# A change to a kernel

A Trainium2 kernel in raw Bass. Each change is traced through the code before it is run; then its result is given, and at the end why.

## The inputs

From the reference program:

~~~python
D_MODEL = 1024
BATCH = 1
SEQ = 256
DEPTH = 1
EPS = 1e-6
GDN_HEADS = 4
GDN_DK = 128
GDN_DV = 128
CONV_K = 4
CHUNK = 64
SWA_HEADS = 8
SWA_DH = 64
DILATED_BRANCHES = ((128, 1), (512, 4), (2048, 16))
SWA_BLOCK = 128
REL_BUCKETS = 32
REL_MAX_DIST = 2048
N_EXPERTS = 32
TOP_K = 4
D_FF = D_MODEL
SWIGLU_LIMIT = 7.0
SWIGLU_ALPHA = 1.702
MOE_BLOCK = 256
IN_WIDTHS = (GDN_HEADS * GDN_DK, GDN_HEADS * GDN_DK, GDN_HEADS * GDN_DV, GDN_HEADS * GDN_DV,
             GDN_HEADS, GDN_HEADS, SWA_HEADS * SWA_DH, SWA_HEADS * SWA_DH, SWA_HEADS * SWA_DH)
IN_DIM = sum(IN_WIDTHS)
CONV_DIM = 2 * GDN_HEADS * GDN_DK + GDN_HEADS * GDN_DV
MIX_WIDTH = GDN_HEADS * GDN_DV + SWA_HEADS * SWA_DH
kernel_name = 'hymba_gdn_dilated_swa_moe'
_drawn_inputs = setup_inputs
def setup_inputs(seed: int = 0) -> dict:
    key = jax.random.key(seed)
    ks = jax.random.split(key, 18)
    f32 = jnp.float32
    L = DEPTH
    nrm = jax.random.normal
    dt = jnp.exp(jax.random.uniform(ks[5], (L, GDN_HEADS), f32, math.log(1e-3), math.log(1e-1)))
    return {
        'x': nrm(ks[0], (BATCH, SEQ, D_MODEL), f32),
        'norm1_w': 1.0 + 0.05 * nrm(ks[1], (L, D_MODEL), f32),
        'w_in': nrm(ks[2], (L, D_MODEL, IN_DIM), f32) * D_MODEL ** -0.5,
        'conv_w': nrm(ks[3], (L, CONV_K, CONV_DIM), f32) * CONV_K ** -0.5,
        'a_log': jnp.log(jax.random.uniform(ks[4], (L, GDN_HEADS), f32, 1.0, 16.0)),
        'dt_bias': dt + jnp.log(-jnp.expm1(-dt)),
        'gdn_norm_w': 1.0 + 0.05 * nrm(ks[6], (L, GDN_DV), f32),
        'q_norm_w': 1.0 + 0.05 * nrm(ks[7], (L, SWA_DH), f32),
        'k_norm_w': 1.0 + 0.05 * nrm(ks[8], (L, SWA_DH), f32),
        'rel_bias': 0.5 * nrm(ks[9], (REL_BUCKETS, SWA_HEADS), f32),
        'w_out': nrm(ks[10], (L, MIX_WIDTH, D_MODEL), f32) * MIX_WIDTH ** -0.5,
        'norm2_w': 1.0 + 0.05 * nrm(ks[11], (L, D_MODEL), f32),
        'w_router': nrm(ks[12], (L, D_MODEL, N_EXPERTS), f32) * D_MODEL ** -0.5,
        'b_router': 0.01 * nrm(ks[13], (L, N_EXPERTS), f32),
        'w_gate_up': nrm(ks[14], (L, N_EXPERTS, D_MODEL, 2 * D_FF), f32) * D_MODEL ** -0.5,
        'b_gate_up': 0.01 * nrm(ks[15], (L, N_EXPERTS, 2 * D_FF), f32),
        'w_down': nrm(ks[16], (L, N_EXPERTS, D_FF, D_MODEL), f32) * D_FF ** -0.5,
        'b_down': 0.01 * nrm(ks[17], (L, N_EXPERTS, D_MODEL), f32),
    }
def setup_inputs(seed=0):
    import zlib
    import numpy as np
    out = dict(_drawn_inputs(seed))
    spreads = {}
    factors = {'k_norm_w': 4.171, 'b_gate_up': 8.0, 'b_down': 8.0}
    for name, (base, spread) in spreads.items():
        noise = np.random.default_rng([zlib.crc32(name.encode()), seed]).standard_normal(out[name].shape)
        drawn = base * np.exp(spread * noise) if base else spread * noise
        out[name] = __import__('jax').numpy.asarray(drawn.astype(out[name].dtype))
    for name, factor in factors.items():
        out[name] = (out[name] * factor).astype(out[name].dtype)
    return out
~~~

## The kernel

This version passes the check below. Parts that the changes do not touch are left out, as marked.

~~~python
import math
from contextlib import ExitStack
import concourse.bass as bass
import numpy as np
from concourse import mybir
ALU = mybir.AluOpType
ACT = mybir.ActivationFunctionType
AX_X = mybir.AxisListType.X
F32 = mybir.dt.float32
I32 = mybir.dt.int32
U32 = mybir.dt.uint32
P = 128
EPS = 1e-6
HG, DK = 4, 128
# ... lines 15 to 18 left out
N_EXP, TOP_K = 32, 4
LIMIT, ALPHA = 7.0, 1.702
SLOTS = 64
MASKED = -1e30
ABSENT = 1024.0
def distance_table(seq):
# ... lines 25 to 30 left out
    held = sum(((dist % dil == 0) & (dist <= window)).astype(np.int32) for window, dil in BRANCHES)
    held = np.where(dist < 0, 0, held)
    table = np.zeros((REL_BUCKETS + 1, seq + P), np.float32)
    table[bucket, np.arange(seq + P)] = 1.0
# ... lines 35 to 54 stand in the diff
        if kind == "gdn":
            n += s in stages
            out[t, s] = n
    return out
# ... lines 59 to 67 stand in the diff
    def mark(self, ins):
        ins.then_inc(self.sem, 1)
        self.n += 1
    def step(self, ins):
        self.mark(ins)
        self.eng.wait_ge(self.sem, self.n)
def hybrid_layer(nc, x, norm1_w, w_in, conv_w, a_log, dt_bias, gdn_norm_w, q_norm_w, k_norm_w,
                 rel_bias, w_out, norm2_w, w_router, b_router, w_gate_up, b_gate_up, w_down,
                 b_down, dist_table, out):
    S, D = x.shape[1], x.shape[2]
    T = S // P
    KT = D // P
    C_GDN = 3 * HG * DK
    C_GATE, C_BA = C_GDN, C_GDN + HG * DK
    C_SWA = C_BA + 2 * HG
    MAXB = N_EXP + (S * TOP_K - N_EXP) // SLOTS + 1
    assert T == 2 and D == 1024 and w_in.shape[2] == C_SWA + 3 * HS * DH
    NB_MAX = MAXB - 1
    TW = S + P
    with ExitStack() as ctx:
        def sb(name, shape, dt=F32):
            return ctx.enter_context(nc.sbuf_tensor(name, shape, dt))
        def sem(name):
            return ctx.enter_context(nc.semaphore(name))
# ... lines 92 to 104 left out
        mats = sb("mats", [P, 6, 512])
        ident = sb("ident", [P, P])
        ones = sb("ones", [P, P])
        ucum = sb("ucum", [P, P])
        ustr = sb("ustr", [P, P])
# ... lines 110 to 114 left out
        col = sb("col", [P, 64])
# ... lines 116 to 121 left out
        nrm = sb("nrm", [P, 8, 32])
        rel = sb("rel", [REL_BUCKETS + 1, HS])
        nbl = sb("nbl", [1, 64], I32)
# ... lines 125 to 130 left out
        MAT = [dict(N=mats[:, 3 * t + 0], L=mats[:, 3 * t + 1], A=mats[:, 3 * t + 2],
                    D=zpm[:, 3 * t + 0], E=zpm[:, 3 * t + 1], F=zpm[:, 3 * t + 2],
# ... lines 133 to 137 left out
        wout = ring[:, 8:12, :].rearrange("p s (j n) -> p (s j) n", n=D)
        bgu = bias[0:N_EXP].rearrange("p h s -> p (h s)")
        bdn = gate[0:N_EXP].rearrange("p t d -> p (t d)")
        wr = sc[:, 0, 0:KT * N_EXP].rearrange("p (k e) -> p k e", e=N_EXP)
        cv = conv[:].rearrange("p c s -> p (c s)").rearrange("p (m n) -> p m n", n=512)
        xg, xgT, gt, up, sg, actT = (cv[:, m] for m in range(6))
        qk = qkT[:].rearrange("p a b s -> p (a b s)").rearrange("p (m n) -> p m n", n=512)
        yb = qk[:, 0]
        SGT = qk[:, 1, 0:S]
        SEL = qk[:, 1, S:S + T * SLOTS].rearrange("p (t s) -> p t s", t=T)
        oh_cur = qk[0:N_EXP, 1, S + T * SLOTS:S + T * SLOTS + SLOTS]
        SG = qk[:, 2, 0:T * 2 * SLOTS].rearrange("p (t s) -> p t s", t=T)
        RM = qk[:, 2, 256:256 + T * MAXB].rearrange("p (t b) -> p t b", t=T)
        GB = qk[:, 2, 256 + T * MAXB:256 + 2 * T * MAXB].rearrange("p (t b) -> p t b", t=T)
        r3 = qk[:, 3]
# ... lines 153 to 166 stand in the diff
        fd_dram = nc.dram_tensor("bias_by_distance", [HS, P, TW], F32, kind="Internal").ap()
        ld_x, ld_nw, ld_ba, ld_small, ld_rel = (sem(n) for n in ("ld_x", "ld_nw", "ld_ba", "ld_small", "ld_rel"))
        ld_win = [sem(f"ld_win{i}") for i in range(4)]
        ld_wout, ld_nw2, ld_wr, ld_moe = sem("ld_wout"), sem("ld_nw2"), sem("ld_wr"), sem("ld_moe")
        ld_slot = [sem(f"ld_slot{i}") for i in range(12)]
        st_dist, ld_bias, st_out = sem("st_dist"), sem("ld_bias"), sem("st_out")
        consts, rel_one = sem("consts"), sem("rel_one")
        dve_step, act_step, pool_step = sem("dve_step"), sem("act_step"), sem("pool_step")
        x_sq, xn_ready, xT_psum, xnT_ready = sem("x_sq"), sem("xn_ready"), sem("xT_psum"), sem("xnT_ready")
        dist_psum, dist_ready, cw_ready = (sem(n) for n in ("dist_psum", "dist_ready", "cw_ready"))
        z_psum, z_evac = sem("z_psum"), sem("z_evac")
        dec_dve, dec_act, g_ready, ug_ready = sem("dec_dve"), sem("dec_act"), sem("g_ready"), sem("ug_ready")
        gc_psum, gcrow_psum, gap_ready, e_ready, emask_ready = (
            sem(n) for n in ("gc_psum", "gcrow_psum", "gap_ready", "e_ready", "emask_ready"))
        swa_sq, swa_ss, swa_root, swa_normed = sem("swa_sq"), sem("swa_ss"), sem("swa_root"), sem("swa_normed")
        qkT_psum = sem("qkT_psum")
        pad_ready, conv_ready, silu_ready, gsilu = sem("pad_ready"), sem("conv_ready"), sem("silu_ready"), sem("gsilu")
        l2_sq, l2_psum, l2_root, l2_done = sem("l2_sq"), sem("l2_psum"), sem("l2_root"), sem("l2_done")
        gdn_psum, gdn_dve, gdn_act = sem("gdn_psum"), sem("gdn_dve"), sem("gdn_act")
        s_psum, s_max, p_exp, p_ready, pt_psum, pt_ready, o_psum, o_ready = (
# ... lines 187 to 193 stand in the diff
        wgu_used, wdn_used = sem("wgu_used"), sem("wdn_used")
        g_min, sig_ready, act_ready, actT_psum, actT_ready = (
            sem(n) for n in ("g_min", "sig_ready", "act_ready", "actT_psum", "actT_ready"))
        S_ready, SG_ready, oh_ready, SGT_psum, SGT_ready = (
            sem(n) for n in ("S_ready", "SG_ready", "oh_ready", "SGT_psum", "SGT_ready"))
        zeroed, xg_psum, xg_ready, xgT_psum, xgT_ready, y_ready, acc_done, out_ready = (
            sem(n) for n in ("zeroed", "xg_psum", "xg_ready", "xgT_psum", "xgT_ready", "y_ready", "acc_done", "out_ready"))
# ... lines 201 to 208 left out
        def heads(ap, h=HG):
# ... lines 210 to 226 left out
        def _(sp):
            sp.dma_start(hx[:], x[0].rearrange("(t p) d -> p t d", p=P)).then_inc(ld_x, 16)
            sp.dma_start(nw[:], norm1_w.to_broadcast([P, D])).then_inc(ld_nw, 16)
# ... lines 230 to 248 left out
            sp.dma_start(nw[:], norm2_w.to_broadcast([P, D])).then_inc(ld_nw2, 16)
# ... lines 250 to 252 left out
            sp.dma_start(bgu, b_gate_up[0]).then_inc(ld_moe, 16)
            sp.wait_ge(gdn_dve, DVE_DONE[1, "N"])
            sp.dma_start(bdn, b_down[0]).then_inc(ld_moe, 16)
# ... lines 256 to 273 left out
        def _(pool):
# ... lines 275 to 304 left out
            for t in range(T):
# ... lines 306 to 308 left out
                st.step(pool.tensor_tensor(heads(m["L"]), heads(m["N"]), wide(gd[:, 2, t], P), ALU.mult))
                st.step(pool.tensor_tensor(heads(m["N"]), heads(m["L"]), each_head(m_in[:]), ALU.mult))
                st.step(pool.tensor_tensor(heads(m["L"]), heads(m["L"]), each_head(m_out[:]), ALU.mult))
                em.mark(pool.tensor_tensor(heads(m["A"]), heads(m["A"]), each_head(ucum[:]), ALU.mult))
            l2, sq = Tally(pool, l2_sq), Tally(pool, swa_sq)
            for u in range(4):
# ... lines 315 to 319 left out
                l2.mark(pool.tensor_tensor(sc[:, u % 2], v, v, ALU.mult))
            for u in range(2 * T):
                pool.wait_ge(z_evac, evacuated(u + 7))
                if u < 2:
                    pool.wait_ge(l2_psum, u + 3)
# ... lines 325 to 330 stand in the diff
            act.dma_start(rel[0:REL_BUCKETS, :], rel_bias).then_inc(ld_rel, 16)
            small = [(gd[:, 0, 0], a_log.to_broadcast([P, HG])),
                     (gd[:, 1, 0], dt_bias.to_broadcast([P, HG])),
                     (col[:, 16:17], gdn_norm_w.rearrange("a d -> d a")),
                     (col[0:DH, 17:18], q_norm_w.rearrange("a d -> d a")),
                     (col[DH:P, 17:18], q_norm_w.rearrange("a d -> d a")),
                     (col[0:DH, 18:19], k_norm_w.rearrange("a d -> d a")),
                     (col[DH:P, 18:19], k_norm_w.rearrange("a d -> d a")),
                     (brt[:], b_router.to_broadcast([P, N_EXP]))]
            for dst, src in small:
                act.dma_start(dst, src).then_inc(ld_small, 16)
# ... lines 342 to 345 left out
            for t in range(T):
                st.step(act.activation(xn[:, t, :], hx[:, t, :], ACT.Square, accum_out=nrm[:, 0, t:t + 1]))
# ... lines 348 to 354 left out
            def evac(u):
                act.wait_ge(z_psum, {1: 1, 0: 2}.get(u, u + 1))
# ... lines 357 to 417 left out
            gdn, pe_, pr = Tally(act, gdn_act), Tally(act, p_exp), Tally(act, pt_ready)
            gs, hs, ht, le = (Tally(act, q) for q in (gsilu, h_sq, hnT_ready, lg_exp))
            for kind, a, s in ORDER:
                if kind == "z":
                    evac(a)
                    if a == 14:
                        act.wait_ge(z_evac, z.n)
# ... lines 425 to 431 left out
                elif kind == "gdn":
                    m, X = MAT[a], bank[2 * a]
                    if s == "M":
                        act.wait_ge(gdn_dve, DVE_DONE[a, 12])
                        gdn.mark(act.activation(m["E"], m["D"], ACT.Square))
                    elif s == "N":
                        act.wait_ge(gdn_dve, DVE_DONE[a, "M"])
                        gdn.mark(act.activation(nrm[:, 6, 4 * a:4 * a + 4], nrm[:, 5, 4 * a:4 * a + 4],
                                                ACT.Sqrt, bias=col[:, 0:1], scale=1.0 / DK))
                    elif s in ACT_STAGES:
                        act.wait_ge(gdn_psum, PE_DONE[a, s])
                        dst = {3: "E", 4: "N", 5: "E", 7: "N", 8: "E", 9: "N"}[s]
                        gdn.mark(act.copy(m[dst], X[:]))
                elif kind == "S":
# ... lines 446 to 448 left out
                    for h in range(n):
                        w = 512 // n
                        pe_.mark(act.activation(sc[:, g % 2, h * w:(h + 1) * w], sc[:, g % 2, h * w:(h + 1) * w],
                                                ACT.Exp, bias=nrm[:, 4, 8 * (g % 2) + h:8 * (g % 2) + h + 1],
                                                accum_out=nrm[:, 4, 16 + 8 * (g % 2) + h:17 + 8 * (g % 2) + h]))
                elif kind == "T":
# ... lines 455 to 457 left out
                    pr.mark(act.copy(pt[:, a % 2], bank[7][:]))
                elif kind == "A":
                    act.wait_ge(h_ready, 2 * a + 2)
                    st.step(act.activation(hn[:, a, :], hx[:, a, :], ACT.Square, accum_out=nrm[:, 0, a:a + 1]))
                    hs.mark(act.activation(nrm[:, 1, a:a + 1], nrm[:, 0, a:a + 1], ACT.Sqrt, bias=col[:, 0:1],
                                           scale=1.0 / D))
                elif kind == "L":
                    for q in range(2):
                        act.wait_ge(hT_psum, 2 * a + q + 1)
                        ht.mark(act.copy(hnT[:, 4 * q:4 * q + 4, a * P:(a + 1) * P], heads(bank[2 * a + q][:])))
                elif kind == "G":
# ... lines 469 to 474 stand in the diff
            act.wait_ge(zeroed, 2)
            yr.mark(act.copy(yb[:, 0:1], yb[:, 0:1]))
            act.wait_ge(tab_ready, 4)
            n_blocks = act.value_load(nbl[0:1, MAXB:MAXB + 1], min_val=N_EXP, max_val=NB_MAX)
            with act.Fori(0, n_blocks) as b:
# ... lines 480 to 482 left out
                act.copy(SGT, bank[7][:, 0:S]).then_inc(SGT_ready, 1)
                act.wait_ge(xg_psum, b + 2)
                act.copy(xg, bank[6][:]).then_inc(xg_ready, 1)
                act.wait_ge(wdn_used, 4 * b + 4)
                act.copy(yb, bank[7][:]).then_inc(y_ready, 1)
        @block.vector
        def _(dve):
# ... lines 490 to 505 left out
            dve.wait_ge(z_evac, evacuated(0))
# ... lines 507 to 533 left out
                    dve.tensor_scalar(MAT[t]["N"][:, h * P:(h + 1) * P], row, mine, 0.0, ALU.subtract, ALU.max)
                    last = dve.tensor_scalar(MAT[t]["A"][:, h * P:(h + 1) * P], row, mine, 0.0,
                                             ALU.subtract, ALU.min)
                gp.mark(last)
            cr, l2 = Tally(dve, conv_ready), Tally(dve, l2_done)
            for u in range(1, 7):
                dve.wait_ge(z_evac, evacuated(u))
# ... lines 541 to 543 left out
                for i in range(1, CONV_K):
                    for c in pair:
                        dve.wait_ge(dve_step, st.n - 1)
                        ins = dve.scalar_tensor_tensor(out=conv[:, c, :], in0=zpad[:, c, i:i + S],
                                                       scalar=cw[:, i, c:c + 1], in1=conv[:, c, :],
                                                       op0=ALU.mult, op1=ALU.add)
# ... lines 550 to 553 left out
            for u in range(4):
                dve.wait_ge(l2_root, u + 1)
                c0 = CONV_AT[u + 1]
                v = conv[:, c0:c0 + 2, :].rearrange("p c s -> p (c s)")
                l2.mark(dve.tensor_tensor(v, v, a1m[:, u], ALU.mult))
            dve.wait_ge(dec_act, 5)
            st.step(dve.tensor_tensor(gd[:, 10], gd[:, 2], gd[:, 7], ALU.mult))
# ... lines 561 to 566 stand in the diff
                    if 8 <= a <= 10:
                        u = a - 8
                        dve.wait_ge(swa_sq, u + 1)
                        ss.mark(dve.reduce_sum(nrm[:, 2, 8 * u:8 * u + 8], heads(sc[:, u % 2], HS), AX_X))
                    continue
                if kind == "n":
                    dve.wait_ge(swa_sq, 4)
                    ss.mark(dve.reduce_sum(nrm[:, 2, 24:32], heads(sc[:, 1], HS), AX_X))
                    dve.wait_ge(swa_root, 1)
                    st.step(dve.reciprocal(nrm[:, 3], nrm[:, 3]))
                    for u in range(2 * T):
# ... lines 578 to 584 stand in the diff
                        dve.wait_ge(h_psum, 2 * a + hf + 1)
                        v = hx[:, a, hf * 512:(hf + 1) * 512]
                        hr.mark(dve.tensor_tensor(v, bank[H_BANK[2 * a + hf]][:], v, ALU.add))
                    continue
                if kind == "R":
                    dve.wait_ge(h_sq, a + 1)
                    dve.wait_ge(ld_nw2, 16)
                    st.step(dve.reciprocal(nrm[:, 1, 2 + a:3 + a], nrm[:, 1, a:a + 1]))
                    for hf in range(2):
                        c = slice(hf * 512, (hf + 1) * 512)
                        hnr.mark(dve.scalar_tensor_tensor(out=hn[:, a, c], in0=hx[:, a, c],
                                                          scalar=nrm[:, 1, 2 + a:3 + a], in1=nw[:, c],
                                                          op0=ALU.mult, op1=ALU.mult))
                    continue
                if kind == "G":
                    dve.wait_ge(lg_psum, a + 1)
                    st.step(dve.tensor_tensor(lg[a], bank[2 * a][:, 0:N_EXP], brt[:], ALU.add))
# ... lines 602 to 604 left out
                    lm.mark(dve.tensor_scalar(nrm[:, 7, a:a + 1], top[a][:, 0:1], -1.0, None, ALU.mult))
                    st.step(dve.max_index(iu, top[a], lg[a]))
                    st.step(dve.tensor_copy(fi, iu))
                    st.step(dve.tensor_tensor(picks[a], iota_e[:].unsqueeze(1).to_broadcast([P, TOP_K, N_EXP]),
                                              wide(fi[:, 0:TOP_K], N_EXP), ALU.is_equal))
                    mr.mark(dve.reduce_sum(mask[a], picks[a].rearrange("p j e -> p e j"), AX_X))
                    dve.wait_ge(lg_exp, a + 1)
# ... lines 612 to 618 stand in the diff
                    X, Y, Z = bank[2 * t], bank[2 * t + 1], bank[4]
                    if s in PE_STAGES:
                        dve.wait_ge(gdn_psum, PE_DONE[t, s])
                    if s == 1:
                        dve.wait_ge(emask_ready, t + 1)
                        st.mark(dve.tensor_tensor(m["N"], X[:], m["N"], ALU.mult))
                        st.mark(dve.tensor_tensor(m["L"], X[:], m["L"], ALU.mult))
                        gdn.mark(dve.tensor_tensor(m["A"], Y[:], m["A"], ALU.mult))
                    elif s == 2:
                        st.step(dve.tensor_copy(m["D"], X[:]))
                        st.step(dve.tensor_tensor(heads(m["G"]), heads(m["D"]), each_head(ident[:]), ALU.add))
                        gdn.mark(dve.tensor_tensor(heads(m["H"]), heads(Z[:]), wide(gd[:, 2, t], P), ALU.mult))
                    elif s == 3:
                        gdn.mark(dve.tensor_copy(m["F"], Y[:]))
                    elif s == 4:
                        st.step(dve.tensor_copy(m["D"], Y[:]))
                        gdn.mark(dve.tensor_tensor(m["G"], Z[:], m["G"], ALU.add))
# ... lines 636 to 640 left out
                        gdn.mark(dve.tensor_copy(m["D"], Y[:]))
# ... lines 642 to 658 left out
                            gdn.mark(dve.tensor_copy(m["D"], X[:]))
                        else:
                            st.step(dve.tensor_tensor(heads(m["F"]), heads(Y[:]), wide(gd[:, 7, t], P), ALU.mult))
                            gdn.mark(dve.tensor_tensor(m["D"], X[:], m["F"], ALU.add))
                    elif s == "M":
                        dve.wait_ge(gdn_act, ACT_DONE[t, "M"])
                        gdn.mark(dve.reduce_sum(nrm[:, 5, 4 * t:4 * t + 4], heads(m["E"]), AX_X))
                    elif s == "N":
                        dve.wait_ge(gdn_act, ACT_DONE[t, "N"])
                        dve.wait_ge(gsilu, 1)
                        st.step(dve.reciprocal(nrm[:, 6, 4 * t:4 * t + 4], nrm[:, 6, 4 * t:4 * t + 4]))
                        st.step(dve.tensor_tensor(heads(m["D"]), heads(m["D"]), wide(nrm[:, 6, 4 * t:4 * t + 4], P),
                                                  ALU.mult))
                        gdn.mark(dve.tensor_tensor(m["D"], m["D"], gate[:, t], ALU.mult))
# ... lines 673 to 678 left out
                if kind == "S":
                    dve.wait_ge(s_psum, g + 1)
# ... lines 681 to 683 left out
                    for r in range(2):
# ... lines 685 to 691 left out
                        st.step(dve.tensor_tensor(o_, i_, b_, ALU.add))
                    c0 = 8 * (g % 2)
                    st.step(dve.reduce_max(nrm[:, 4, c0:c0 + n], heads(sc[:, g % 2], n), AX_X))
                    sm.mark(dve.tensor_scalar(nrm[:, 4, c0:c0 + n], nrm[:, 4, c0:c0 + n], -1.0, None, ALU.mult))
                elif kind == "T":
# ... lines 697 to 699 left out
                    st.step(dve.reciprocal(nrm[:, 4, c0:c0 + n], nrm[:, 4, c0:c0 + n]))
                    v = heads(sc[:, g % 2], n)
                    pr.mark(dve.tensor_tensor(v, v, wide(nrm[:, 4, c0:c0 + n], 512 // n), ALU.mult))
                else:
                    dve.wait_ge(o_psum, g + 1)
                    if g >= 2:
                        orr.mark(dve.tensor_copy(mix_swa[:, g - 2, P:2 * P], bank[7][:, 0:P]))
                    else:
                        orr.mark(dve.tensor_copy(mix_swa[:, 2 * g:2 * g + 2, 0:P],
# ... lines 709 to 721 stand in the diff
            for t in range(T):
                ins = dve.tensor_scalar(SEL[:, t, :], slot2[:, 0, :], rm[t][:, 0:1], None, ALU.is_equal)
            ins.then_inc(S_ready, 1)
# ... lines 725 to 732 stand in the diff
                                             op1=ALU.mult))
            rt = Tally(dve, rt_ready)
            rt.step(dve.scalar_tensor_tensor(out=ohr, in0=since, scalar=-float(SLOTS), in1=oh, op0=ALU.mult,
# ... lines 736 to 751 stand in the diff
                for t in range(T):
                    ins = dve.tensor_scalar(SEL[:, t, :], slot2[:, 0, :], RM[:, t, bass.ds(b + 1, 1)], None,
                                            ALU.is_equal)
                ins.then_inc(S_ready, 1)
                for t in range(T):
                    ins = dve.tensor_scalar(SG[:, t, :], slot2[:].rearrange("p a s -> p (a s)"),
                                            RM[:, t, bass.ds(b, 1)], GB[:, t, bass.ds(b, 1)],
                                            ALU.is_equal, ALU.mult)
# ... lines 760 to 765 left out
                dve.scalar_tensor_tensor(out=up, in0=up, scalar=1.0, in1=gt, op0=ALU.add,
                                         op1=ALU.mult).then_inc(dve_step, 1)
# ... lines 768 to 771 left out
                dve.tensor_tensor(up, up, sg, ALU.mult).then_inc(act_ready, 1)
# ... lines 773 to 777 left out
            for t in range(T):
                for hf in range(2):
                    v = hx[:, t, hf * 512:(hf + 1) * 512]
                    ins = dve.tensor_tensor(v, bank[2 * t + hf][:], v, ALU.add)
                ins.then_inc(out_ready, 1)
        @block.tensor
        def _(pe):
            mm, tp = pe.matmul, pe.transpose
            pe.wait_ge(consts, 17)
            xt = Tally(pe, xT_psum)
            for i in range(2 * T):
                t, q = divmod(i, 2)
                pe.wait_ge(xn_ready, t + 1)
                for k in range(4):
                    ins = tp(bank[i][:, k * P:(k + 1) * P], xn[:, t, (4 * q + k) * P:(4 * q + k + 1) * P],
                             ident[:])
                xt.mark(ins)
            z = Tally(pe, z_psum)
            def ring_bank(user):
                i = RING.index(user)
# ... lines 798 to 813 stand in the diff
                        for k in range(KT):
                            ins = mm(dst[:, 8 * t:8 * t + 8], xnT[:, k, t * P:(t + 1) * P], wba[:, k, :],
                                     start=k == 0, stop=k == KT - 1)
                    z.mark(ins)
                    return
                j, half = divmod(u - 1, 2)
# ... lines 820 to 826 stand in the diff
                    for c in range(2):
                        c0 = (2 * half + c) * P
# ... lines 829 to 835 stand in the diff
            pe.wait_ge(rel_one, 1)
            mm(bank[4][0:HS, 0:TW], rel[:], dtab, start=True, stop=True)
            Tally(pe, dist_psum).mark(tp(bank[4][:, TW:TW + CONV_K * 12], cw_rows, ident[0:CONV_K * 12, 0:CONV_K * 12]))
            unit(0)
            unit(2)
            pe.wait_ge(g_ready, T)
            pe.wait_ge(cw_ready, 1)
            for t in range(T):
                mm(bank[4][:, 4 * t:4 * t + 4], ucum[:], gd[:, 9, t], start=True, stop=True)
                ins = mm(bank[4][:, 8 + 4 * t:12 + 4 * t], ones[:], gd[:, 9, t], start=True, stop=True)
            Tally(pe, gc_psum).mark(ins)
            unit(3)
            gr = Tally(pe, gcrow_psum)
            for t in range(T):
                pe.wait_ge(ug_ready, HG * (t + 1))
                gr.mark(mm(bank[t][:], ones[:], ug[:, t, :], start=True, stop=True))
# ... lines 852 to 856 left out
            for u in (4, 5):
                unit(u)
            l2_sum(0)
            l2_sum(1)
            unit(6)
# ... lines 862 to 864 left out
            gdn = Tally(pe, gdn_psum)
            sp_, pp, op = Tally(pe, s_psum), Tally(pe, pt_psum), Tally(pe, o_psum)
            kT = lambda t, h: conv[:, HG + h, t * P:(t + 1) * P]
            qT = lambda t, h: conv[:, h, t * P:(t + 1) * P]
            vT = lambda t, h: conv[:, 2 * HG + h, t * P:(t + 1) * P]
            hp = Tally(pe, h_psum)
            def project(i, ks):
                t, hf = divmod(i, 2)
                for k in ks:
                    lhsT = mix_gdn[:, k] if k < HG else mix_swa[:, k - HG]
# ... lines 875 to 886 stand in the diff
                if kind == "f":
                    pe.wait_ge(swa_normed, a + 1)
                    dst = ring_bank(f"f{a}")
                    for c in range(4):
                        ins = tp(dst[:, c * P:(c + 1) * P], zswa[:, a, c * P:(c + 1) * P], ident[:])
                    qt.mark(ins)
                    continue
                if kind == "W":
                    if a == 0:
                        pe.wait_ge(ld_wout, 16)
                        pe.wait_ge(o_ready, 2)
                        pe.wait_ge(gdn_dve, DVE_DONE[0, 13])
# ... lines 899 to 910 stand in the diff
                    for q in range(2):
                        pe.wait_ge(hn_ready, 2 * a + q + 1)
                        for k in range(4):
                            c = (4 * q + k) * P
                            ins = tp(bank[2 * a + q][:, k * P:(k + 1) * P], hn[:, a, c:c + P], ident[:])
                        ht.mark(ins)
                    pe.wait_ge(ld_wr, 16)
                    for k in range(KT):
                        if k % 4 == 0:
                            pe.wait_ge(hnT_ready, 2 * a + 1 + (k == 4))
                        ins = mm(bank[2 * a][:, 0:N_EXP], hnT[:, k, a * P:(a + 1) * P], wr[:, k, :],
                                 start=k == 0, stop=k == KT - 1)
                    lp.mark(ins)
                    continue
                if kind == "gdn" and s not in PE_STAGES:
                    continue
                if kind == "gdn":
# ... lines 928 to 938 stand in the diff
                            last = mm(dst[:, c], lhsT(h) if callable(lhsT) else lhsT[:, c],
                                      rhs(h) if callable(rhs) else rhs[:, c], start=start, stop=stop)
                        return last
                    def flip(dst, src):
                        for h in range(HG):
                            c = slice(h * P, (h + 1) * P)
                            last = tp(dst[:, c], src(h) if callable(src) else src[:, c], ident[:])
# ... lines 946 to 950 left out
                    elif s == 2:
                        flip(X, m["N"])
# ... lines 953 to 990 left out
                    elif s == 13:
                        ins = flip(X, m["D"])
                    gdn.mark(ins)
                    continue
                g = a
                if kind == "S":
                    pe.wait_ge(z_evac, len(RING))
                    if g >= 1:
                        pe.wait_ge(s_max, g)
                    for i in range(2 if g >= 2 else 4):
                        r = i % 2
                        pair, qt0, n = (g - 2, 1, S) if g >= 2 else (2 * g + i // 2, 0, P)
                        c0 = 0 if g >= 2 else (i // 2) * P
                        ins = mm(swa_s[r][:, c0:c0 + n], qkT[DH * r:DH * (r + 1), 0, pair, qt0 * P:(qt0 + 1) * P],
                                 qkT[DH * r:DH * (r + 1), 1, pair, 0:n], start=True, stop=True)
# ... lines 1006 to 1018 stand in the diff
                            for j in range(2):
                                ins = mm(bank[7][DH * r:DH * (r + 1), 0:P], zswa[:, 4 + j, h * DH:(h + 1) * DH],
                                         pt[:, g % 2, (2 * r + j) * P:(2 * r + j + 1) * P],
                                         start=j == 0, stop=j == 1)
                    else:
                        for i in range(4):
                            h, r = 4 * g + i, i % 2
                            ins = mm(bank[7][DH * r:DH * (r + 1), (i // 2) * P:(i // 2 + 1) * P],
                                     zswa[:, 4, h * DH:(h + 1) * DH], pt[:, g % 2, i * P:(i + 1) * P],
# ... lines 1028 to 1038 stand in the diff
                    for hf in range(2):
                        last = mm(bank[6][SLOTS * hf:SLOTS * (hf + 1), :], SEL[:, t, :],
                                  hn[:, t, hf * 512:(hf + 1) * 512], start=t == 0, stop=t == T - 1)
                last.then_inc(xg_psum, 1)
            def gather_flip():
# ... lines 1044 to 1062 stand in the diff
                mm(bank[7][:, c], rmT[:, t * P:(t + 1) * P], oh, start=True, stop=False)
                mm(bank[7][:, c], ones[0:N_EXP, :], ohr, start=False, stop=True)
# ... lines 1065 to 1077 stand in the diff
                        last = mm(bank[2 * t + hf][:], SGT[SLOTS * hf:SLOTS * (hf + 1), t * P:(t + 1) * P],
                                  yb[SLOTS * hf:SLOTS * (hf + 1), :], start=False, stop=False,
                                  skip_group_check=True)
                last.then_inc(acc_done, 1)
            n_blocks = pe.value_load(nbl[0:1, MAXB:MAXB + 1], min_val=N_EXP, max_val=NB_MAX)
            def gate_up(b):
# ... lines 1084 to 1086 left out
                for dst, hf, c0 in order:
                    mm(dst[SLOTS * hf:SLOTS * (hf + 1), :], oh_cur, bgu[:, c0:c0 + 512], start=True, stop=False)
                for k in range(KT):
                    pe.wait_ge(ld_slot[k], 16 * (b + 1))
                    c = (k % 4) * P + (k // 4) * SLOTS
                    for dst, hf, c0 in order:
                        last = mm(dst[SLOTS * hf:SLOTS * (hf + 1), :], xgT[:, c:c + SLOTS],
# ... lines 1094 to 1120 left out
            pe.wait_ge(zeroed, 2)
# ... lines 1122 to 1147 left out
~~~

## The check

Each version is built for the chip and then run in the instruction-level simulator with its race detector on. The run must end, and the outputs must be finite and agree with the reference within bounds. A version can fail by a data race, a semaphore race, a deadlock, NaN or inf, wrong values, a read of memory that it has not written, or a refusal by the build. The simulator fills memory that was never written with NaN and refuses most reads of bytes that still belong to an earlier tile.

## Change 1, to the kernel above

~~~diff
--- before.py
+++ after.py
@@ -35,20 +35,22 @@
     table[REL_BUCKETS] = np.where(held > 0, np.log(np.maximum(held, 1)), MASKED)
     return table
 RING = [1, 0, *range(2, 12), "f0", "f1", "f2", "f3"]
-LATE_UNITS = [12, 13, 14]
+LATE_UNITS = {12: 4, 13: 7, 14: 4}
 def attention_order():
-    text = ("z7 01 11 z8 02 12 z9 03 13 z10 04 14 n0 z11 f0 f1 05 15 f2 f3 06 16 S0 z12 07 17 S1 08 T0 "
-            "z13 09 O0 0A T1 S2 0B O1 z14 0C 1K T2 S3 0M 18 O2 0N T3 S4 19 0D O3 1A W0 T4 S5 1B O4 1C W1 "
-            "1M T5 A0 O5 1N W2 W3 R0 1D L0 X2 X3 A1 G0 R1 L1 G1")
+    text = ("z7 01 11 z8 02 12 z9 03 13 z10 04 14 n0 z11 f0 f1 05 15 f2 f3 06 16 S0 z12 07 17 S1 08 y13 09 "
+            "z13 0A T0 y14 0B O0 T1 0C O1 z14 1K S2 18 S3 T2 0M O2 19 T3 0N S4 0D O3 1A W0 T4 X0 S5 1B O4 W1 1C "
+            "X1 1M T5 A0 O5 W2 1N W3 R0 1D L0 G0 X2 X3 A1 B0 C0 R1 L1 G1")
     names = {str(i): i for i in range(10)} | {"A": 10, "B": 11, "C": 12, "D": 13, "K": "K", "M": "M", "N": "N"}
     return [("gdn", int(w[0]), names[w[1]]) if w[0] in "01" else (w[0], int(w[1:]), None)
             for w in text.split()]
 ORDER = attention_order()
-BANK7 = [(kind, a) for kind, a, _ in ORDER if kind in "TO" or (kind == "z" and a in LATE_UNITS)]
 PE_STAGES = {1, 2, 3, 4, 5, 6, 7, "K", 8, 9, 10, 11, 12, 13}
 DVE_STAGES = PE_STAGES | {"M", "N"}
 ACT_STAGES = {3, 4, 5, 7, 8, 9, "M", "N"}
-SHARED_BANK_STAGES = {2, 4, 5, 8, 9, "K"}
+BANK4_STAGES = {2, 4, 5, 8, 9}
+BANK4 = [step for step in ORDER if (step[0] == "gdn" and step[2] in BANK4_STAGES)
+         or (step[0] == "z" and LATE_UNITS.get(step[1]) == 4)]
+BANK7 = [step for step in ORDER if step[0] in "TO" or (step[0] == "z" and LATE_UNITS.get(step[1]) == 7)]
 def stage_counts(stages):
     n, out = 0, {}
     for kind, t, s in ORDER:
@@ -59,9 +61,9 @@
 PE_DONE, DVE_DONE, ACT_DONE = (stage_counts(x) for x in (PE_STAGES, DVE_STAGES, ACT_STAGES))
 GDN_SEQ = [(t, s) for kind, t, s in ORDER if kind == "gdn"]
 def evacuated(user):
-    return (RING + LATE_UNITS).index(user) + 1
+    return (RING + list(LATE_UNITS)).index(user) + 1
 def z_bank(user):
-    return 7 if user in LATE_UNITS else 5 + RING.index(user) % 3
+    return LATE_UNITS[user] if user in LATE_UNITS else 5 + RING.index(user) % 3
 class Tally:
     def __init__(self, eng, sem):
         self.eng, self.sem, self.n = eng, sem, 0
@@ -153,14 +155,14 @@
         top = [r3[:, 16 * t:16 * t + 8] for t in range(T)]
         ex = [r3[:, 16 * t + 8:16 * t + 8 + TOP_K] for t in range(T)]
         picks = [r3[:, 64 + 128 * t:192 + 128 * t].rearrange("p (j e) -> p j e", j=TOP_K) for t in range(T)]
-        shares = [qk[:, 0, 128 * t:128 * t + 128].rearrange("p (j e) -> p j e", j=TOP_K) for t in range(T)]
+        shares = [mats[:, 2, 128 * t:128 * t + 128].rearrange("p (j e) -> p j e", j=TOP_K) for t in range(T)]
         lg = [r3[:, 320 + 32 * t:352 + 32 * t] for t in range(T)]
         mask = [r3[:, 384 + 32 * t:416 + 32 * t] for t in range(T)]
         rm = [r3[:, 448 + 32 * t:480 + 32 * t] for t in range(T)]
         masks, rms = r3[:, 384:448], r3[:, 448:512]
         gates = [qk[:, 2, 32 * t:32 * t + 32] for t in range(T)]
         oh, ohr, since = r3[0:N_EXP, 0:MAXB], r3[0:N_EXP, 64:64 + MAXB], r3[0:N_EXP, 128:128 + MAXB]
-        rmT, gT = qk[0:N_EXP, 0, 0:S], qk[0:N_EXP, 0, S:2 * S]
+        rmT, gT = mats[0:N_EXP, 0, 0:S], mats[0:N_EXP, 1, 0:S]
         more, end, beg = (col[0:N_EXP, c:c + 1] for c in (24, 25, 26))
         bank = [ctx.enter_context(nc.psum_tensor(f"bank{i}", [P, 512], F32)) for i in range(8)]
         swa_s = [bank[5], bank[6]]
@@ -187,7 +189,8 @@
             sem(n) for n in ("s_psum", "s_max", "p_exp", "p_ready", "pt_psum", "pt_ready", "o_psum", "o_ready"))
         h_psum, h_ready, h_sq, hn_ready, hT_psum, hnT_ready = (
             sem(n) for n in ("h_psum", "h_ready", "h_sq", "hn_ready", "hT_psum", "hnT_ready"))
-        lg_psum, lg_max, lg_exp, mask_ready = (sem(n) for n in ("lg_psum", "lg_max", "lg_exp", "mask_ready"))
+        lg_psum, lg_max, lg_exp, mask_ready, gates_ready, gT_psum, gT_ready = (
+            sem(n) for n in ("lg_psum", "lg_max", "lg_exp", "mask_ready", "gates_ready", "gT_psum", "gT_ready"))
         cnt_psum, nb_ready, end_psum, rm_ready, rt_psum, rt_ready, tab_psum, tab_ready = (
             sem(n) for n in ("cnt_psum", "nb_ready", "end_psum", "rm_ready", "rt_psum", "rt_ready", "tab_psum",
                              "tab_ready"))
@@ -325,6 +328,9 @@
                 else:
                     pool.wait_ge(swa_ss, u - 1)
                 sq.mark(pool.tensor_tensor(sc[:, u % 2], zswa[:, u], zswa[:, u], ALU.mult))
+            pool.wait_ge(s_psum, 6)
+            pool.memset(yb, 0.0).then_inc(zeroed, 1)
+            pool.memset(SGT, 0.0).then_inc(zeroed, 1)
         @block.scalar
         def _(act):
             act.dma_start(wba[:], win[:, :, C_BA:C_BA + 2 * HG]).then_inc(ld_ba, 16)
@@ -469,6 +475,11 @@
                     act.wait_ge(lg_max, a + 1)
                     le.mark(act.activation(ex[a], top[a][:, 0:TOP_K], ACT.Exp, bias=nrm[:, 7, a:a + 1],
                                            accum_out=nrm[:, 7, 2 + a:3 + a]))
+                elif kind == "B":
+                    act.wait_ge(gT_psum, a + 1)
+                    Tally(act, gT_ready).mark(act.copy(gT[:, a * P:(a + 1) * P], bank[7][0:N_EXP, a * P:(a + 1) * P]))
+            act.wait_ge(gT_psum, T)
+            Tally(act, gT_ready).mark(act.copy(gT[:, P:2 * P], bank[7][0:N_EXP, P:2 * P]))
             act.wait_ge(xg_psum, 1)
             xr, yr, sr, gr2 = Tally(act, xg_ready), Tally(act, y_ready), Tally(act, sig_ready), Tally(act, SGT_ready)
             xr.mark(act.copy(xg, bank[6][:]))
@@ -561,6 +572,7 @@
             gdn, ss, sn = Tally(dve, gdn_dve), Tally(dve, swa_ss), Tally(dve, swa_normed)
             sm, pr, orr = Tally(dve, s_max), Tally(dve, p_ready), Tally(dve, o_ready)
             hr, hnr, lm, mr = (Tally(dve, q) for q in (h_ready, hn_ready, lg_max, mask_ready))
+            gr2 = Tally(dve, gates_ready)
             n_exp = 0
             for kind, a, s in ORDER:
                 if kind == "z":
@@ -578,7 +590,7 @@
                         sn.mark(dve.tensor_tensor(heads(zswa[:, u], HS), heads(zswa[:, u], HS),
                                                   wide(nrm[:, 3, 8 * u:8 * u + 8], DH), ALU.mult))
                     continue
-                if kind in "fWXL":
+                if kind in "yfWXLBC":
                     continue
                 if kind == "A":
                     for hf in range(2):
@@ -612,7 +624,7 @@
                     st.mark(dve.reciprocal(nrm[:, 7, 4 + a:5 + a], nrm[:, 7, 2 + a:3 + a]))
                     st.step(dve.tensor_tensor(shares[a], picks[a], wide(ex[a], N_EXP), ALU.mult))
                     st.step(dve.reduce_sum(gates[a], shares[a].rearrange("p j e -> p e j"), AX_X))
-                    st.step(dve.tensor_scalar(gates[a], gates[a], nrm[:, 7, 4 + a:5 + a], None, ALU.mult))
+                    gr2.mark(dve.tensor_scalar(gates[a], gates[a], nrm[:, 7, 4 + a:5 + a], None, ALU.mult))
                     continue
                 if kind == "gdn":
                     t, m = a, MAT[a]
@@ -709,13 +721,13 @@
                                                  bank[7][:, 0:S].rearrange("p (q i) -> p q i", q=2)))
             dve.wait_ge(cnt_psum, 1)
             nb = Tally(dve, nb_ready)
-            cnt = bank[3][0:N_EXP, 0:1]
+            cnt = bank[5][0:N_EXP, 0:1]
             st.step(dve.tensor_scalar(more, cnt, float(SLOTS), None, ALU.is_gt))
             for j in range(2, S // SLOTS):
                 ins = dve.scalar_tensor_tensor(out=more, in0=cnt, scalar=float(j * SLOTS), in1=more,
                                                op0=ALU.is_gt, op1=ALU.add)
                 (st.step if j < S // SLOTS - 1 else nb.mark)(ins)
-            st.step(dve.scalar_tensor_tensor(out=rms, in0=bank[2][:, 0:T * N_EXP], scalar=ABSENT, in1=masks,
+            st.step(dve.scalar_tensor_tensor(out=rms, in0=bank[4][:, 0:T * N_EXP], scalar=ABSENT, in1=masks,
                                              op0=ALU.add, op1=ALU.mult))
             rmr = Tally(dve, rm_ready)
             rmr.step(dve.tensor_scalar(rms, rms, -ABSENT, None, ALU.add))
@@ -725,8 +737,8 @@
             dve.tensor_copy(oh_cur, own[:, 0:1].to_broadcast([N_EXP, SLOTS])).then_inc(oh_ready, 1)
             dve.wait_ge(end_psum, 1)
             tr = Tally(dve, tab_ready)
-            st.step(dve.tensor_scalar(col[0:N_EXP, 25:27], bank[3][0:N_EXP, 1:3], float(N_EXP), None, ALU.add))
-            tr.mark(dve.tensor_scalar(nbl[0:1, MAXB:MAXB + 1], bank[3][0:1, 4:5], float(N_EXP), None, ALU.add))
+            st.step(dve.tensor_scalar(col[0:N_EXP, 25:27], bank[5][0:N_EXP, 1:3], float(N_EXP), None, ALU.add))
+            tr.mark(dve.tensor_scalar(nbl[0:1, MAXB:MAXB + 1], bank[5][0:1, 4:5], float(N_EXP), None, ALU.add))
             st.mark(dve.tensor_scalar(since, iota_b[:], beg, 1.0, ALU.subtract, ALU.add))
             st.step(dve.tensor_scalar(oh, iota_b[:], beg, None, ALU.is_ge))
             st.step(dve.scalar_tensor_tensor(out=oh, in0=iota_b[:], scalar=end, in1=oh, op0=ALU.is_lt,
@@ -736,16 +748,13 @@
                                              op1=ALU.mult))
             rt.mark(dve.tensor_tensor(oh, oh, own[:], ALU.add))
             dve.wait_ge(rt_psum, 1)
-            rt.mark(dve.tensor_copy(rmT, bank[4][0:N_EXP, 0:S]))
-            rt.mark(dve.tensor_copy(gT, bank[5][0:N_EXP, 0:S]))
+            rt.mark(dve.tensor_copy(rmT, bank[4][0:N_EXP, P:P + S]))
             dve.wait_ge(tab_psum, 1)
             tr.mark(dve.tensor_copy(nbl[0:1, 0:MAXB], bank[4][0:1, 0:MAXB]))
             tr.mark(dve.tensor_copy(RM, bank[7][:, 0:T * MAXB].rearrange("p (t b) -> p t b", t=T)))
             tr.step(dve.tensor_copy(GB, bank[7][:, 128:128 + T * MAXB].rearrange("p (t b) -> p t b", t=T)))
             dve.wait_ge(xgT_psum, 1)
             dve.tensor_copy(xgT, bank[6][:]).then_inc(xgT_ready, 1)
-            dve.memset(yb, 0.0).then_inc(zeroed, 1)
-            dve.memset(SGT, 0.0).then_inc(zeroed, 1)
             n_blocks = dve.value_load(nbl[0:1, MAXB:MAXB + 1], min_val=N_EXP, max_val=NB_MAX)
             with dve.Fori(0, n_blocks) as b:
                 dve.wait_ge(xg_psum, b + 1)
@@ -798,16 +807,26 @@
                 if i >= 3:
                     pe.wait_ge(z_evac, i - 2)
                 return bank[z_bank(user)]
-            def take_bank7(user):
-                i = BANK7.index(user)
-                kind, a = BANK7[i - 1] if i else ("z", "f2")
-                if kind == "z":
-                    pe.wait_ge(z_evac, evacuated(a))
+            def take_shared(step):
+                for users, first in ((BANK4, None), (BANK7, ("z", "f2", None))):
+                    if step not in users:
+                        continue
+                    i = users.index(step)
+                    kind, a, s = (users[i - 1] if i else first) or ("", 0, None)
+                    if kind == "z":
+                        pe.wait_ge(z_evac, evacuated(a))
+                    elif kind == "gdn":
+                        pe.wait_ge(gdn_dve, DVE_DONE[a, s])
+                    elif kind:
+                        pe.wait_ge(pt_ready if kind == "T" else o_ready, a + 1)
+            def unit(u, ks=range(KT)):
+                if ks[0]:
+                    dst = bank[z_bank(u)]
+                elif u in LATE_UNITS:
+                    take_shared(("z", u, None))
+                    dst = bank[z_bank(u)]
                 else:
-                    pe.wait_ge(pt_ready if kind == "T" else o_ready, a + 1)
-                return bank[7]
-            def unit(u):
-                dst = take_bank7(("z", u)) if u in LATE_UNITS else ring_bank(u)
+                    dst = ring_bank(u)
                 if u == 0:
                     pe.wait_ge(ld_ba, 16)
                     for t in range(T):
@@ -820,7 +839,7 @@
                 pe.wait_ge(ld_win[j % 4], 16 * (j // 4 + 1))
                 w = piece(j)
                 if j >= 3:
-                    for k in range(KT):
+                    for k in ks:
                         ins = mm(dst[:], xnT[:, k, half * P:(half + 1) * P], w[:, k, :],
                                  start=k == 0, stop=k == KT - 1)
                 else:
@@ -829,7 +848,8 @@
                         for k in range(KT):
                             ins = mm(dst[:, c * S:(c + 1) * S], w[:, k, c0:c0 + P], xnT[:, k, :],
                                      start=k == 0, stop=k == KT - 1)
-                z.mark(ins)
+                if ks[-1] == KT - 1:
+                    z.mark(ins)
             pe.wait_ge(xnT_ready, 2 * T)
             unit(1)
             pe.wait_ge(ld_rel, 48)
@@ -875,12 +895,31 @@
                     last = mm(bank[H_BANK[i]][:], lhsT[:, t * P:(t + 1) * P],
                               wout[:, k, hf * 512:(hf + 1) * 512], start=k == HG, stop=k == HG - 1)
                 return last
+            def open_mixture(t, halves):
+                pe.wait_ge(ld_moe, 32)
+                pe.wait_ge(gT_ready, t + 1)
+                for hf in halves:
+                    mm(bank[2 * t + hf][:], gT[:, t * P:(t + 1) * P], bdn[:, hf * 512:(hf + 1) * 512],
+                       start=True, stop=False, skip_group_check=True)
             ht, lp = Tally(pe, hT_psum), Tally(pe, lg_psum)
             for kind, a, s in ORDER:
-                if kind == "z":
-                    unit(a)
-                    if a == 7:
+                if kind in "yz":
+                    halved = ("y", a, None) in ORDER
+                    if kind == "y":
+                        unit(a, range(KT // 2))
+                    else:
+                        unit(a, range(KT // 2 if halved else 0, KT))
+                    if (kind, a) == ("z", 7):
                         pe.wait_ge(l2_done, 4)
+                    continue
+                if kind == "B":
+                    if a == 0:
+                        pe.wait_ge(o_ready, 6)
+                    pe.wait_ge(gates_ready, a + 1)
+                    Tally(pe, gT_psum).mark(tp(bank[7][0:N_EXP, a * P:(a + 1) * P], gates[a], ident[:]))
+                    continue
+                if kind == "C":
+                    open_mixture(a, (0, 1))
                     continue
                 if kind in "nARG":
                     continue
@@ -899,12 +938,10 @@
                     if a == 2:
                         pe.wait_ge(o_ready, 6)
                         pe.wait_ge(s_max, 6)
-                    ins = project(a, range(HG, KT))
-                    if a < 2:
-                        hp.mark(project(a, range(HG)))
+                    project(a, range(HG, KT))
                     continue
                 if kind == "X":
-                    pe.wait_ge(gdn_dve, DVE_DONE[1, 13])
+                    pe.wait_ge(gdn_dve, DVE_DONE[a // 2, 13])
                     hp.mark(project(a, range(HG)))
                     continue
                 if kind == "L":
@@ -928,11 +965,14 @@
                     t, m = a, MAT[a]
                     X, Y, Z = bank[2 * t], bank[2 * t + 1], bank[4]
                     at = GDN_SEQ.index((t, s))
-                    before = [q for q in GDN_SEQ[:at] if q[0] == t or s in SHARED_BANK_STAGES]
+                    before = [q for q in GDN_SEQ[:at] if q[0] == t]
                     if before:
                         pe.wait_ge(gdn_dve, DVE_DONE[before[-1]])
                         if ACT_DONE[before[-1]]:
                             pe.wait_ge(gdn_act, ACT_DONE[before[-1]])
+                    if s == "K":
+                        pe.wait_ge(gdn_dve, DVE_DONE[0, 12])
+                    take_shared((kind, t, s))
                     def product(dst, lhsT, rhs, start=True, stop=True):
                         for h in range(HG):
                             c = slice(h * P, (h + 1) * P)
@@ -1006,13 +1046,13 @@
                     sp_.mark(ins)
                 elif kind == "T":
                     pe.wait_ge(p_ready, g + 1)
-                    take_bank7((kind, g))
+                    take_shared((kind, g, None))
                     for c in range(4):
                         ins = tp(bank[7][:, c * P:(c + 1) * P], sc[:, g % 2, c * P:(c + 1) * P], ident[:])
                     pp.mark(ins)
                 else:
                     pe.wait_ge(pt_ready, g + 1)
-                    take_bank7((kind, g))
+                    take_shared((kind, g, None))
                     if g >= 2:
                         for r in range(2):
                             h = 2 * (g - 2) + r
@@ -1028,11 +1068,11 @@
                                      start=True, stop=True)
                     op.mark(ins)
             pe.wait_ge(mask_ready, T)
-            mm(bank[2][:, 0:32], ustr[:], mask[0], start=True, stop=True)
-            mm(bank[2][:, 32:64], ustr[:], mask[1], start=True, stop=False)
-            mm(bank[2][:, 32:64], ones[:], mask[0], start=False, stop=True)
-            for t in range(T):
-                ins = mm(bank[3][0:N_EXP, 0:1], mask[t], ones[:, 0:1], start=t == 0, stop=t == T - 1)
+            mm(bank[4][:, 0:32], ustr[:], mask[0], start=True, stop=True)
+            mm(bank[4][:, 32:64], ustr[:], mask[1], start=True, stop=False)
+            mm(bank[4][:, 32:64], ones[:], mask[0], start=False, stop=True)
+            for t in range(T):
+                ins = mm(bank[5][0:N_EXP, 0:1], mask[t], ones[:, 0:1], start=t == 0, stop=t == T - 1)
             Tally(pe, cnt_psum).mark(ins)
             def gather():
                 for t in range(T):
@@ -1044,19 +1084,20 @@
                 for c in range(4):
                     last = tp(bank[6][:, c * P:(c + 1) * P], xg[:, c * P:(c + 1) * P], ident[:])
                 last.then_inc(xgT_psum, 1)
+            pe.wait_ge(gates_ready, T)
+            Tally(pe, gT_psum).mark(tp(bank[7][0:N_EXP, P:2 * P], gates[1], ident[:]))
             pe.wait_ge(nb_ready, 1)
+            mm(bank[5][0:N_EXP, 1:2], ucum[0:N_EXP, 0:N_EXP], more, start=True, stop=True)
+            mm(bank[5][0:N_EXP, 2:3], ustr[0:N_EXP, 0:N_EXP], more, start=True, stop=True)
+            Tally(pe, end_psum).mark(mm(bank[5][0:1, 4:5], ones[0:N_EXP, 0:1], more, start=True, stop=True))
             pe.wait_ge(rm_ready, 1)
-            mm(bank[3][0:N_EXP, 1:2], ucum[0:N_EXP, 0:N_EXP], more, start=True, stop=True)
-            mm(bank[3][0:N_EXP, 2:3], ustr[0:N_EXP, 0:N_EXP], more, start=True, stop=True)
-            Tally(pe, end_psum).mark(mm(bank[3][0:1, 4:5], ones[0:N_EXP, 0:1], more, start=True, stop=True))
-            for t in range(T):
-                tp(bank[4][0:N_EXP, t * P:(t + 1) * P], rm[t], ident[:])
+            for t in range(T):
+                ins = tp(bank[4][0:N_EXP, (t + 1) * P:(t + 2) * P], rm[t], ident[:])
+            Tally(pe, rt_psum).mark(ins)
             pe.wait_ge(S_ready, 1)
-            for t in range(T):
-                ins = tp(bank[5][0:N_EXP, t * P:(t + 1) * P], gates[t], ident[:])
-            Tally(pe, rt_psum).mark(ins)
             gather()
-            pe.wait_ge(rt_ready, 4)
+            pe.wait_ge(rt_ready, 3)
+            pe.wait_ge(gT_ready, T)
             mm(bank[4][0:1, 0:MAXB], col[0:N_EXP, 8:9], oh, start=True, stop=True)
             for t in range(T):
                 c = slice(t * MAXB, (t + 1) * MAXB)
@@ -1065,13 +1106,9 @@
                 ins = mm(bank[7][:, 128 + t * MAXB:128 + (t + 1) * MAXB], gT[:, t * P:(t + 1) * P], oh,
                          start=True, stop=True)
             Tally(pe, tab_psum).mark(ins)
-            pe.wait_ge(ld_moe, 32)
-            for t in range(T):
-                for hf in range(2):
-                    mm(bank[2 * t + hf][:], gT[:, t * P:(t + 1) * P], bdn[:, hf * 512:(hf + 1) * 512],
-                       start=True, stop=False, skip_group_check=True)
             pe.wait_ge(xg_ready, 1)
             gather_flip()
+            open_mixture(1, (0, 1))
             def combine():
                 for t in range(T):
                     for hf in range(2):
~~~

### Trace

1. Hunks in order.
 - `LATE_UNITS` becomes a map (12→bank 4, 13→7, 14→4); new `ORDER` adds `y13 y14 X0 X1 B0 C0`; `BANK4`, `BANK7` are step lists; `K` leaves the shared set.
 - `evacuated`, `z_bank` follow the map.
 - `shares`, `rmT`, `gT` move from `qk[:,0]` to `mats[:,2]`, `[:,0]`, `[:,1]`.
 - New semaphores `gates_ready`, `gT_psum`, `gT_ready`.
 - Pool zeroes `yb`, `SGT` after `s_psum` 6; the DVE memsets go.
 - ACT copies `gT` from bank 7.
 - DVE: skip list, `gates_ready` mark, counts in bank 5, ranks in bank 4, `rmT` from bank 4 columns 128:384.
 - PE: `take_shared`, split `unit`, `open_mixture`, `W`/`X` split, per-chunk `before`, reordered routing tail, `rt_ready` 3.

2. Parsing. `y13` gives `("y", 13, None)`, so `halved` is true for 13 and 14 only. DVE skips y, B, C by `kind in "yfWXLBC"`; "gdn" is not a substring of it, nor of "yz" or "TO". The printed ACT branches have none for y or C. PE handles each.

3. Split units. y13 calls `unit(13, range(4))`; `ks[0]` is 0, so `take_shared(("z",13,None))` runs; k=0 starts, k=3 does not stop, and `ks[-1]==7` is false, so no mark. z13 has ks 4..7, the same bank 7, no new take, and marks. `z_psum` is therefore 13, 14, 15 at z12, z13, z14, matching ACT's `u + 1`. Does anything write the open bank in between? y13 to z13 holds only 09 (banks 0 and 4). y14 to z14 holds 0B, O0, T1, 0C, O1: bank 7 and chunk 0's stages. B and C were not shared-bank stages before either. Their bodies are left out, but `BANK4_STAGES` and the old set agree on them. Unit 0 still returns early after its own mark.

4. Bank 4 hand-over. `BANK4` is 02 12 04 14 05 15 z12 08 09 z14 18 19. 02 has no predecessor, but its own `before` waits for DVE stage 01, which follows DVE's earlier work in program order. 12 waits `DVE_DONE[0,2]`, and the last DVE operation of stage 2 is the Z read, marked. Stage 4 likewise marks its Z read last. z12 waits `DVE_DONE[1,5]`; 08 waits `evacuated(12)` = 17; z14, taken at y14, waits `DVE_DONE[0,9]`; 18 waits `evacuated(14)` = 19. ACT's stage copies read `X`, never bank 4.
 Does ACT evacuate the right bank? The evac body is left out; `z_bank` returns the new number.

5. Bank 7 hand-over: z13 T0 O0 T1 O1 T2 O2 ... T5 O5. z13 waits `evacuated("f2")` = 15; f2 has ring index 14, bank 5+14%3 = 7. T0 waits 18, O0 waits `pt_ready` 1, T1 waits `o_ready` 1. O2 onward reads `zswa[:,5]` from unit 12; PE already waited for its evacuation at 08. O0 reads unit 11, covered by S's wait for 16.

6. Stage K. It formerly waited on every preceding stage, whose last was 0C. Now it waits on its own 17 and on `DVE_DONE[0,12]`, which is 0C. ACT's 09 of chunk 0 was waited by PE at 0A. Does K write bank 4, where z14 has just finished? Its product lines are left out. Nothing printed puts K there, and the explicit replacement wait concerns 0C's result. This stays a residual risk.

7. Deadlock walk. PE at 08 needs ACT z12; ACT's order S0 z12 07 17 S1 08 puts it before anything that needs PE 08. y14 needs DVE 09, whose PE part precedes. DVE A0 waits `h_psum` 2, marked by X0 and X1, both ahead of T5 on PE. W2 waits `o_ready` 6; DVE reaches O5 after A0, and ACT's T5 precedes its A0. 1D needs DVE 1N, which precedes R0 on DVE. X2 and X3 wait `DVE_DONE[1,13]`, before G0 on DVE; A1 needs `h_psum` 3 and 4 from them. No cycle.

8. Projection. W opens with k=4, X closes with k=3. X0, X1 wait `DVE_DONE[0,13]`; X2, X3 `DVE_DONE[1,13]`. `H_BANK` is left out. Could B0 overwrite a projection held in bank 7? W2 waits `o_ready` 6, the data in `mix_swa`, and `s_max` 6, the release of banks 5 and 6; that fits banks 5 and 6 for i = 2, 3. If the banks were 0 and 1 for the first pair, W0's wait for `DVE_DONE[0,13]` frees both.

9. Gate table. DVE marks `gates_ready` on the final multiply; the preceding steps waited on the reciprocal and the sum. PE B0 waits `o_ready` 6 (bank 7 free) and `gates_ready` 1, then transposes into columns 0:128. ACT waits `gT_psum` 1 and copies, raising `gT_ready` to 1. C0 waits that and `ld_moe` 32. The new `Tally` objects reset only a Python counter that no one uses. The second transpose into bank 7 follows C0's `gT_ready` wait on PE, so it cannot meet ACT's first read in the same bank, a collision the Trainium skill treats as an error. ACT's second copy precedes the table products through `pe.wait_ge(gT_ready, T)`.
 `bdn` loads after DVE 1N, which precedes C0; `bgu`'s wait is left out, but the full 32 is needed from both transfers, as the skill asks of a shared DMA semaphore.

10. Mixture banks. At C0, bank 0 held logits 0, read before `gates_ready` 1; bank 1 held hn transposes, covered by `hnT_ready`. Afterwards L1 uses banks 2 and 3 only, and the tail uses 4 to 7. `open_mixture(1)` writes 2 and 3 after `gates_ready` T and the hnT waits. The later accumulation adds where the written-bits were set: the 128-column lhsT sets all quadrants.

11. Aliases. `shares[0]` in `mats[:,2]` is chunk 0's A, `gT` its L, `rmT` its N. Writes start at G0, after `lg_psum` 1, thus behind all chunk-0 and chunk-1 PE stages. The three slices are disjoint. `mats` uses elsewhere are left out apart from MAT.
 Pool's memsets wait `s_psum` 6: S5 is the last q/k reader of `qkT`, and the skill says matmuls complete in program order. `yb` and `SGT` have no remaining other owner since `shares`, `rmT`, `gT` moved; `SEL` starts at column 256. ACT and PE wait `zeroed` 2, both increments from Pool. SBUF memset on Pool is legal.

12. Tail. Counts go to bank 5 after `mask_ready` 2, behind A1 on DVE. `nb_ready` marks the last read of `cnt`, and only then does PE write columns 1, 2, 4. Bank 4's rank read ends at `rm_ready` 1, before the transposes into 128:384; DVE reads exactly `P:P + S`. `rt` marks: ohr 1, oh 2, rmT 3, so `rt_ready` 3 is exact, and the product into bank 4 columns `0:MAXB` follows that read. `tab_ready` still reaches 4. `SG` overwrites `gates` only after `tab_psum`, behind both transposes.

13. Weighing: no printed line gives a failure. The riskiest access is `gT`'s transpose in bank 7, closed by `pe.wait_ge(o_ready, 6)`, with K's bank and `H_BANK` unseen. If something fails, a race on a PSUM bank is likeliest; the forecast is a pass.

Verdict before the run: it passes the check (chance of passing: 77 in 100).

### Result

The version passed the check.

## Why change 1 passed

A near version deadlocked:

~~~text
DeadlockException: Deadlock detected!
simulate(): machine quiescent with 20 timeline(s) still parked — deadlock:
  core 0 I-1545: parked on SemWait { wait: SyncWait { sync_type: semaphore, id: 165, ant_name: Some("gdn_dve"), wait_mode: sem_ge_imm, wait_value: Some(16), wait_reg: None }, receive_overhead_ns: 12 }
  core 0 I-295: parked on SemWait { wait: SyncWait { sync_type: semaphore, id: 167, ant_name: Some("s_psum"), wait_mode: sem_ge_imm, wait_value: Some(6), wait_reg: None }, receive_overhead_ns: 35 }
[cut]
~~~

From that version to this one:

~~~diff
--- before.py
+++ after.py
@@ -36,9 +36,9 @@
     return table
 RING = [1, 0, *range(2, 12), "f0", "f1", "f2", "f3"]
-LATE_UNITS = {12: 4, 13: 4, 14: 4}
+LATE_UNITS = {12: 4, 13: 7, 14: 4}
 def attention_order():
-    text = ("z7 01 11 z8 02 12 z9 03 13 z10 04 14 n0 z11 f0 f1 05 15 f2 f3 06 16 S0 z12 07 17 S1 08 T0 "
-            "y13 09 O0 z13 0A T1 S2 0B O1 y14 0C T2 z14 1K S3 18 O2 0M T3 19 0N S4 0D O3 1A W0 T4 X0 S5 1B O4 "
-            "W1 1C X1 1M T5 A0 O5 W2 1N W3 R0 1D L0 G0 X2 X3 A1 B0 C0 R1 L1 G1")
+    text = ("z7 01 11 z8 02 12 z9 03 13 z10 04 14 n0 z11 f0 f1 05 15 f2 f3 06 16 S0 z12 07 17 S1 08 y13 09 "
+            "z13 0A T0 y14 0B O0 T1 0C O1 z14 1K S2 18 S3 T2 0M O2 19 T3 0N S4 0D O3 1A W0 T4 X0 S5 1B O4 W1 1C "
+            "X1 1M T5 A0 O5 W2 1N W3 R0 1D L0 G0 X2 X3 A1 B0 C0 R1 L1 G1")
     names = {str(i): i for i in range(10)} | {"A": 10, "B": 11, "C": 12, "D": 13, "K": "K", "M": "M", "N": "N"}
     return [("gdn", int(w[0]), names[w[1]]) if w[0] in "01" else (w[0], int(w[1:]), None)
~~~

The easiest place to break is the split unit. `take_shared(("z", u, None))` runs at the `y` step, but `BANK4` and `BANK7` list only the `z` step, so the wait is on the last user before `z`. The rule, from the code: no other user of that bank may stand between `y` and `z`.

In the near version unit 13 was in bank 4, with `08 T0 y13 09 O0 z13`. `BANK4` then held `z12 08 09 z13`, so y13 waited for `DVE_DONE[0, 9]`. Counting DVE's gdn marks from 01 to 09 gives 16, the parked `gdn_dve` wait. PE issues 09 only after y13, so it waited on its own later work. The message does not name the engine; I-1545 is likely PE's. The `s_psum` wait for 6 fits Pool's memset and follows from the stop.

Here `LATE_UNITS` holds `13: 7`. Only 09, outside `BANK7`, stands between y13 and z13, and the predecessor is f2, with `z_evac` 15. Unit 14 stays in bank 4: 0B, O0, T1, 0C and O1 lie between y14 and z14, none in `BANK4`, and its predecessor 09 precedes y14.

On a chip. No chip run of this version is shown, and a pass in the simulator leaves that open.

The trace in hindsight. The forecast was right. Step 3 decided it, by listing what stands between each `y` and `z`; step 4 gave z14's wait on 09, step 5 z13's wait of 15 on f2, and step 7 found 09 ahead of y14. Step 13 named the `gT` transpose in bank 7 as the riskiest access; the near version shows that the split unit's place in the order was easier to break. Steps 3, 4, 6, 8, 9 and 11 touched left-out lines: the bodies of stages B and C, the ACT evacuation, K's products, `H_BANK`, the wait for `bgu` and other uses of `mats`. The pass settles in the simulator the doubts over K and `H_BANK`.

To carry over. When one unit of work is split around other steps but its shared-bank predecessor is looked up at the second half's position, check that no user of that bank stands between the halves; otherwise the first half can wait for a step its own engine issues later.
